# A change to a kernel

A Trainium2 kernel in Tile. Each change is traced through the code before it is run; then its result is given, and at the end why.

## The inputs

From the reference program:

~~~python
D_MODEL = 1024
BATCH = 1
SEQ = 256
DEPTH = 1
GRID_W = 64
CTX_LEN = 256
N_HEADS = 4
D_KEY = D_MODEL // 2
D_VAL = D_MODEL
HEAD_K = D_KEY // N_HEADS
HEAD_V = D_VAL // N_HEADS
DECAY_RANK = 16
DECAY_TAU = 16.0
CHUNK = 64
D_CONV = D_MODEL
CONV_W = 3
D_FF = ((-(-8 * D_MODEL // 3)) + 255) // 256 * 256
EPS = 1e-6
IN_SPLITS = (D_KEY, D_KEY, D_VAL, D_VAL, 2 * DECAY_RANK, D_CONV, D_CONV, D_CONV, D_MODEL, D_MODEL)
N_IN = sum(IN_SPLITS)
Q_BLOCK = 128
D_FF_2 = 2816
FFN_RES_WEIGHT = 0.5
ADA_SUBLAYERS = 3
ADA_WIDTH = ADA_SUBLAYERS * 3 * D_MODEL
MLA_HEADS = 8
MLA_Q_RANK = 256
MLA_KV_RANK = 128
MLA_NOPE = 64
MLA_ROPE = 32
MLA_V = 64
ROPE_THETA = 10000.0
CA_HEADS = 8
CA_HEAD_DIM = 64
CA_LEFT_CHUNKS = 8
CA_BAND = CA_LEFT_CHUNKS + 1
MAX_REL_DIST = 256
CA_WIDTH = CA_HEADS * CA_HEAD_DIM
MLA_OUT_WIDTH = MLA_HEADS * MLA_V
W_IN_COLS = MLA_Q_RANK + MLA_KV_RANK + MLA_ROPE + 3 * CA_WIDTH + 2 * D_MODEL
NEG_INF = -1e30
_drawn_inputs = setup_inputs
def setup_inputs(seed=0):
    out = dict(first_inputs(seed))
    for name, value in second_inputs(seed + 1).items():
        if name != "x":
            out[name + "_2"] = value
    return out
def setup_inputs(seed=0):
    import zlib
    import numpy as np
    out = dict(_drawn_inputs(seed))
    spreads = {}
    factors = {'ctx': 2.909,
     'c_ctx': 4.092,
     'b_ada': 4.261,
     'g_mix': 6.292,
     'w_dec_up': 3.168,
     'b_dec': 38.377,
     'g_head': 64.0,
     'g_ffn': 29.118,
     'g_final': 2.794,
     'mla_q_norm_2': 8.0,
     'mla_kv_norm_2': 3.252,
     'rel_bias_2': 4.617,
     'ffn2_norm_2': 3.999}
    for name, (base, spread) in spreads.items():
        noise = np.random.default_rng([zlib.crc32(name.encode()), seed]).standard_normal(out[name].shape)
        drawn = base * np.exp(spread * noise) if base else spread * noise
        out[name] = __import__('jax').numpy.asarray(drawn.astype(out[name].dtype))
    for name, factor in factors.items():
        out[name] = (out[name] * factor).astype(out[name].dtype)
    return out
~~~

## The kernel

This version passes the check below. Parts that the changes do not touch are left out, as marked.

~~~python
from contextlib import ExitStack
import numpy as np
import concourse.bass as bass
import concourse.tile as tile
from concourse import mybir
from concourse.masks import make_identity
from concourse._compat import with_exitstack
F32 = mybir.dt.float32
F32R = mybir.dt.float32r
BF16 = mybir.dt.bfloat16
I32 = mybir.dt.int32
U8 = mybir.dt.uint8
AF = mybir.ActivationFunctionType
ALU = mybir.AluOpType
ENG = mybir.EngineType
PSUM = bass.MemoryType.PSUM
P = 128
D = 1024
KT = 8
T = 256
NB = 2
F = 2816
FT = F // P
EPS = 1e-6
NPAGES = 14
RECENT = 16
SPARE = 8
HALVES = (slice(0, 512), slice(512, D))
LOOK = 2
AGE = 5
HF = 3
NEG = -1e30
QUEUE = ("f0", "f0", "f0", "f0", "f1", "f1", "gt1", "gt1", "gt2", "gt2", "f1", "f1", "g1", "g1",
         "m2", "m2", "m2", "m2", "g2", "g2", "f2", "f2", "f2", "f2", "g3", "g3")
POINTS = ("v0 v1 v2 v3 cv2 cv3 gb0 gb1 co1 g0 g1 f0i2 f0i4 f0i6 f0i8 f0i10 f0o1 f0o4 "
          "f1i2 f1i4 f1i6 f1i8 f1i10 f1o2 f2i3 f2i5").split()
C_Q, C_K, C_V, C_G, C_DD, C_CB, C_CC, C_CH, C_GA, C_GB = (
    0, 512, 1024, 2048, 3072, 3104, 4128, 5152, 6176, 7200)
C2_LAT, C2_CQ, C2_CK, C2_CV, C2_GA, C2_GB = 0, 416, 928, 1440, 1952, 2976
R_C, R_CC, R_C2, R_GMIX, R_BADA, R_GFFN, R_END = 0, 8, 16, 24, 32, 48, 56
R_ADA, R_WCONV, R_BDEC, R_QN, R_KVN, R_N1, R_MIXN, R_N2, R_END2 = 0, 64, 88, 96, 98, 99, 107, 115, 123
def flat(ap):
    return ap.rearrange("p a b -> p (a b)")
class Buf:
    def __init__(self, ap, page, off, size):
        self.ap, self.page, self.off, self.size = ap, page, off, size
class Page:
    def __init__(self, tile_, kind):
        self.tile, self.kind = tile_, kind
        self.free = [(8, 0, -1000)]
    def take(self, size, piece):
        z, off, stamp = piece
        self.free.remove(piece)
        while z > size:
            z //= 2
            self.free.append((z, off + z, stamp))
        return off
    def give(self, off, size, stamp):
        while size < 8:
            mate = next((f for f in self.free if f[0] == size and f[1] == off ^ size), None)
            if mate is None:
                break
            self.free.remove(mate)
            off &= ~size
            size *= 2
            stamp = max(stamp, mate[2])
        self.free.append((size, off, stamp))
class Arena:
    def __init__(self, pool, n):
        self.pool, self.n, self.open, self.clock, self.spare = pool, n, [], 0, 0
    def get(self, *dims, dt=F32):
        n = 1
        for d in dims:
            n *= d
        size = 1
        while size * 256 < n:
            size *= 2
        self.clock += 1
        found = [(self.clock - p[2] < RECENT, p[0], p[2], i) for i, pg in enumerate(self.open)
                 if pg.kind == dt for p in pg.free if p[0] >= size]
        best = min(found, default=None)
        if best is None or (best[0] and len(self.open) < self.n - self.spare):
            assert len(self.open) < self.n, "arena is full"
            pg = Page(self.pool.tile([P, 2048], dt, tag="page", name="page"), dt)
            self.open.append(pg)
            piece = pg.free[0]
        else:
            pg = self.open[best[3]]
            piece = next(p for p in pg.free if p[0] == best[1] and p[2] == best[2])
        off = pg.take(size, piece)
        ap = pg.tile[:, off * 256:off * 256 + n]
        if len(dims) == 2:
            ap = ap.rearrange("p (a b) -> p a b", a=dims[0])
        elif len(dims) == 3:
            ap = ap.rearrange("p (a b c) -> p a b c", a=dims[0], b=dims[1])
        return Buf(ap, pg, off, size)
    def put(self, *bufs):
        for b in bufs:
            b.page.give(b.off, b.size, self.clock)
            if b.page.free[0][0] == 8:
                self.open.remove(b.page)
def f_(ap):
    return ap.bitcast(F32)
@with_exitstack
def kernel_body(ctx: ExitStack, tc: tile.TileContext, I: dict, out: bass.AP):
    nc = tc.nc
    V, S, G, TE, SP = nc.vector, nc.scalar, nc.gpsimd, nc.tensor, nc.sync
    const = ctx.enter_context(tc.tile_pool(name="const", bufs=1))
    wrp = ctx.enter_context(tc.tile_pool(name="wrp", bufs=3))
    whp = ctx.enter_context(tc.tile_pool(name="whp", bufs=4))
    wlp = ctx.enter_context(tc.tile_pool(name="wlp", bufs=4))
    pgp = ctx.enter_context(tc.tile_pool(name="pgp", bufs=NPAGES))
    smp = ctx.enter_context(tc.tile_pool(name="smp", bufs=24))
    pa = ctx.enter_context(tc.tile_pool(name="pa", bufs=5, space=PSUM))
    pt = ctx.enter_context(tc.tile_pool(name="pt", bufs=3, space=PSUM))
    ar = Arena(pgp, NPAGES)
    def acc_bank():
        return pa.tile([P, 512], F32, tag="a", name="a")
    def tmp_bank():
        return pt.tile([P, 512], F32, tag="t", name="t")
    def small(n):
        return smp.tile([P, 16], F32, tag="s", name="s")[:, :n]
    ident = const.tile([P, P], F32, tag="ident", name="ident")
    make_identity(nc, ident)
    ones = const.tile([P, P], F32, tag="ones", name="ones")
    V.memset(ones, 1.0)
    mhalf = const.tile([P, 16], F32, tag="mhalf", name="mhalf")
    V.memset(mhalf, -0.5)
    sel = const.tile([P, 2], F32, tag="sel", name="sel")
    V.tensor_reduce(sel, ident.rearrange("p (g m) -> p m g", g=4)[:, 0:2, :],
                    axis=mybir.AxisListType.X, op=ALU.add)
    def rows(tile_, r0, src, eng=S):
        eng.dma_start(tile_[r0:r0 + src.shape[0], :], src)
    rows1b, rows2b = ar.get(P), ar.get(P)
    rows1, rows2 = rows1b.ap, rows2b.ap
    x_in = {}
    def load_tokens(m):
        for t in range(NB):
            x_in[m, t] = ar.get(D)
            SP.dma_start(x_in[m, t].ap, I[("x", "ctx")[m]][t * P:(t + 1) * P, :])
    raws = {}
    def load_raws(q):
        for which in (1, 0):
            c0 = (1 - which) * D + q * 256
            raws[which, q] = b = ar.get(KT, 256)
            SP.dma_start(b.ap, I["w_ada"][:, c0:c0 + 256].rearrange("(k p) c -> p k c", p=P))
    wdec = ar.get(2, 512)
    ev = ar.get(512)
    G.memset(wdec.ap, 0.0)
    load_tokens(0)
    rows(rows1, R_C, I["c"])
    rows(rows1, R_CC, I["c_ctx"])
    rows(rows1, R_C2, I["c_2"])
    rows(rows1, R_GMIX, I["g_mix"])
    rows(rows1, R_BADA, I["b_ada"][0:16, :])
    rows(rows1, R_GFFN, I["g_ffn"])
    load_raws(0)
    v1 = const.tile([P, R_END], F32, tag="v1", name="v1")
    v2 = const.tile([P, R_END2], F32, tag="v2", name="v2")
    ps = tmp_bank()
    TE.transpose(ps[:, :R_END], rows1[:R_END, :], ident[:R_END, :R_END])
    V.tensor_copy(v1, ps[:, :R_END])
    def vcol2(r, n=1):
        return v2[:, r:r + n]
    cs1 = const.tile([P, KT, 32], F32, tag="cs1", name="cs1")
    V.memset(cs1, 0.0)
    S.activation(cs1[:, :, 0:1], v1[:, R_C:R_C + 8].unsqueeze(2), AF.Silu)
    S.activation(cs1[:, :, 1:2], v1[:, R_CC:R_CC + 8].unsqueeze(2), AF.Silu)
    cs2 = const.tile([P, KT], F32, tag="cs2", name="cs2")
    S.activation(cs2, v1[:, R_C2:R_C2 + 8], AF.Silu)
    def vcol(r, n=1):
        return v1[:, r:r + n]
    def rstd_of(ss, n, inv):
        ms = small(n)
        V.tensor_scalar(ms, ss, inv, EPS, op0=ALU.mult, op1=ALU.add)
        r = small(n)
        G.tensor_tensor(r, ms, mhalf[:, :n], op=ALU.pow)
        return r
    def normed(src):
        xn = ar.get(D)
        ss = small(1)
        S.activation(xn.ap, src, AF.Square, accum_out=ss)
        r = rstd_of(ss, 1, 1.0 / D)
        V.tensor_scalar(xn.ap[:, :512], src[:, :512], r, None, op0=ALU.mult)
        S.activation(xn.ap[:, 512:], src[:, 512:], AF.Copy, scale=r)
        return xn
    class Act:
        def __init__(self, nk):
            self.h, self.l = ar.get(nk, T, dt=F32R), ar.get(nk, T, dt=F32R)
            self.H, self.L = self.h.ap, self.l.ap
        def drop(self):
            ar.put(self.h, self.l)
        def hs(self, k, sl):
            return self.H[:, k, sl]
        def ls(self, k, sl):
            return self.L[:, k, sl]
    TS = [slice(0, P), slice(P, 2 * P)]
    ALLT = slice(0, T)
    def norm_mod_T(src, t, AB, act):
        xn = normed(src)
        for g in range(2):
# ... lines 202 to 229 left out
        ar.put(xn)
    def split_T(src, t, act):
        nk = src.shape[1] // P
        for g in range(0, nk, 4):
            n = min(4, nk - g)
            ps = tmp_bank().rearrange("p (a b) -> p a b", a=4)
            for j in range(n):
                TE.transpose(ps[:, j, :], src[:, (g + j) * P:(g + j + 1) * P], ident)
            kk = slice(g, g + n)
            S.copy(act.H[:, kk, TS[t]], ps[:, :n, :])
            V.tensor_sub(act.L[:, kk, TS[t]], ps[:, :n, :], f_(act.H[:, kk, TS[t]]))
    plan, made, taken = [], [], [0]
    class Slab:
        def __init__(self, w, r0, nk, c0, n):
            raw = wrp.tile([P, 2048], F32, tag="raw", name="raw")[:, :nk * n]
            SP.dma_start(raw.rearrange("p (k c) -> p k c", k=nk),
                         I[w][r0:r0 + nk * P, c0:c0 + n].rearrange("(k p) c -> p k c", p=P))
            self.raw, self.k0, self.nk = raw, r0 // P, nk
        def split(self):
            raw, nk = self.raw, self.nk
            n = raw.shape[1]
            hi = whp.tile([P, 2048], F32R, tag="hi", name="hi")[:, :n]
            S.copy(hi, raw)
            lo = wlp.tile([P, 2048], F32R, tag="lo", name="lo")[:, :n]
            V.tensor_sub(lo, raw, f_(hi))
            self.H = hi.rearrange("p (k c) -> p k c", k=nk)
            self.L = lo.rearrange("p (k c) -> p k c", k=nk)
    def ahead(n):
        while len(made) < min(len(plan), n):
            made.append(Slab(*plan[len(made)]))
            made[-1].split()
    def take(*spec):
        i = taken[0]
        assert plan[i] == spec, (plan[i], spec)
        ahead(i + 1 + LOOK)
        taken[0] += 1
        s, made[i] = made[i], None
        return s
    def plan_tok(w, c0, n):
        plan.extend((w, r, 4, c0, n) for r in (0, 512))
    def plan_out(w, nk):
        plan.extend((w, i * 2 * P, 2, 0, D) for i in range(nk // 2))
    def plan_ffn(w1, w2):
        for r in (0, 512):
            plan.extend((w1, r, 4, c, 512) for c in (0, F))
        for p in range(2, FT // 2):
            plan.extend((w1, 0, KT, c + p * 256, 256) for c in (0, F))
        plan_out(w2, FT)
# ... lines 278 to 305 left out
    def mm_tok(ps, act, k, t, slab, kk, cs, start, stop):
        xh, xl = act.hs(k, TS[t]), act.ls(k, TS[t])
        wh, wl = slab.H[:, kk, cs], slab.L[:, kk, cs]
        TE.matmul(ps, lhsT=xh, rhs=wh, start=start, stop=False)
        TE.matmul(ps, lhsT=xh, rhs=wl, start=False, stop=False)
        TE.matmul(ps, lhsT=xl, rhs=wh, start=False, stop=stop)
    def mm_col(ps, act, k, slab, kk, cs, start, stop):
        xh, xl = act.hs(k, ALLT), act.ls(k, ALLT)
        wh, wl = slab.H[:, kk, cs], slab.L[:, kk, cs]
        TE.matmul(ps, lhsT=wh, rhs=xh, start=start, stop=False)
        TE.matmul(ps, lhsT=wh, rhs=xl, start=False, stop=False)
        TE.matmul(ps, lhsT=wl, rhs=xh, start=False, stop=stop)
    def proj_cols(act, w, c0, m):
        slab = take(w, 0, KT, c0, m * P)
        ps = acc_bank().rearrange("p (a b) -> p a b", a=2)
        for i in range(m):
            for k in range(KT):
                mm_col(ps[:, i, :], act, k, slab, k, slice(i * P, (i + 1) * P),
                       start=(i == 0 and k == 0), stop=(i == m - 1 and k == KT - 1))
        return ps
    def proj_tok_slab(pss, act, w, r0, c0, n):
        s = take(w, r0, 4, c0, n)
        for kk in range(4):
            for t in range(NB):
                k = s.k0 + kk
                mm_tok(pss[t][:, :n], act, k, t, s, kk, slice(0, n), k == 0, k == KT - 1)
    def proj_tok(act, w, c0, n):
        pss = [acc_bank() for _ in range(NB)]
        for r in (0, 512):
            proj_tok_slab(pss, act, w, r, c0, n)
        return pss
# ... lines 337 to 340 left out
        def go(s, t, halves=HALVES):
            for kk in range(2):
                k = s.k0 + kk
                act, ka = act_of(k)
                for cs in halves:
                    mm_tok(pss[t][cs.start // 512], act, ka, t, s, kk, cs, k == 0, k == nk - 1)
# ... lines 347 to 368 left out
    def ada_acc(w, c0, cs):
        acc = ar.get(512)
        for half in range(2):
            rb = ar.get(4, 512)
            raw = rb.ap
            r0 = half * 512
            SP.dma_start(raw, w[r0:r0 + 512, c0:c0 + 512].rearrange("(k p) c -> p k c", p=P))
            for kk in range(4):
                k = half * 4 + kk
                if k == 0:
                    V.tensor_scalar(acc.ap, raw[:, kk, :], cs[:, k:k + 1], None, op0=ALU.mult)
                else:
                    V.scalar_tensor_tensor(acc.ap, raw[:, kk, :], cs[:, k:k + 1], acc.ap,
                                           op0=ALU.mult, op1=ALU.add)
            ar.put(rb)
        return acc
    cs1v = const.tile([P, KT], F32, tag="cs1v", name="cs1v")
    S.activation(cs1v, v1[:, R_C:R_C + 8], AF.Silu)
    def ada_gate(w, b, c0, cs, half, gate_of, scale):
        acc = ada_acc(w, c0 + half * 512, cs)
        brow = ar.get(512)
        r = (c0 + half * 512) // P
        SP.dma_start(brow.ap[0:1, :], b[r:r + 4, :].rearrange("(o r) c -> o (r c)", o=1))
        V.tensor_add(acc.ap[0:1, :], acc.ap[0:1, :], brow.ap[0:1, :])
        ar.put(brow)
        dst = gate_of()
        def rest():
            ps = tmp_bank()
            TE.matmul(ps, lhsT=ones, rhs=acc.ap, start=True, stop=True)
            S.activation(dst.ap[:, half * 512:half * 512 + 512], ps, AF.Copy, scale=scale)
            ar.put(acc)
        return rest
    def ada_vec(w, c0, cs, half, AB, which, bcol, gcol):
        acc = ada_acc(w, c0 + half * 512, cs)
        def rest():
            ps = tmp_bank()
            for j in range(4):
                TE.matmul(ps[:, j:j + 1], lhsT=acc.ap[:, j * P:(j + 1) * P], rhs=ones[:, 0:1],
                          start=True, stop=True)
            hs = slice(half * 4, half * 4 + 4)
            if which == 1:
                V.tensor_add(AB[:, 1, hs], ps[:, 0:4], bcol[:, hs])
            else:
                tmp = small(4)
                V.tensor_add(tmp, ps[:, 0:4], bcol[:, hs])
                V.scalar_tensor_tensor(AB[:, 0, hs], tmp, 1.0, gcol[:, hs],
                                       op0=ALU.add, op1=ALU.mult)
            ar.put(acc)
        return rest
    def ab_tile(i):
        return const.tile([P, 2, KT], F32, tag=f"ab{i}", name=f"ab{i}")
    jobs = []
    jobs = {}
    def vec_jobs(name, w, c_sh, c_sc, cs, AB, b_sh, b_sc, gcol):
        jobs[name] = []
        for half in range(2):
            jobs[name].append(lambda half=half: ada_vec(w, c_sh, cs, half, AB, 1, b_sh, None))
            jobs[name].append(lambda half=half: ada_vec(w, c_sc, cs, half, AB, 0, b_sc, gcol))
    gate = {}
    def gate_jobs(name, w, b, c0, cs, scale):
        def gate_of():
            if name not in gate:
                gate[name] = ar.get(D)
            return gate[name]
        jobs[name] = [lambda half=half: ada_gate(w, b, c0, cs, half, gate_of, scale)
                      for half in range(2)]
    pending, clock = [], [0]
    def flush(age=0):
        while pending and clock[0] - pending[0][0] >= age:
            pending.pop(0)[1]()
    queue = list(QUEUE)
    def made_all(*names):
        assert not pending and not any(jobs[n] for n in names)
    def at(point, age=2):
        clock[0] += age
        flush(AGE)
        for _ in range(POINTS.count(point)):
            if queue:
                pending.append((clock[0], jobs[queue.pop(0)].pop(0)()))
    AB_f0, AB_f1, AB_m2, AB_f2 = (ab_tile(i) for i in range(4))
    wa, wa2, b1, b2 = I["w_ada"], I["w_ada_2"], I["b_ada"], I["b_ada_2"]
# ... lines 450 to 461 left out
    AB1 = [const.tile([P, 2, KT], F32, tag=f"abs{m}", name=f"abs{m}") for m in range(2)]
    xT = [ar.get(KT, T), ar.get(KT, T)]
    def start_norm(m):
        for t in range(NB):
            x, junk = x_in[m, t].ap, flat(xT[m].ap)[:, t * D:(t + 1) * D]
            ss = small(1)
            S.activation(junk, x, AF.Square, accum_out=ss)
            r = rstd_of(ss, 1, 1.0 / D)
            V.tensor_scalar(x, x, r, None, op0=ALU.mult)
    def start_transpose(m):
        for t in range(NB):
            for g in range(2):
                ps = tmp_bank().rearrange("p (a b) -> p a b", a=4)
                for j in range(4):
                    k = 4 * g + j
                    TE.transpose(ps[:, j, :], x_in[m, t].ap[:, k * P:(k + 1) * P], ident)
                (V.tensor_copy if g else S.copy)(xT[m].ap[:, 4 * g:4 * g + 4, TS[t]], ps)
            ar.put(x_in[m, t])
    def start_gemv(q):
        ps = acc_bank()
        for i, which in enumerate((1, 0)):
            rb = raws[which, q]
            for s in range(2):
                for g in range(4):
                    TE.matmul(ps[32 * g:32 * g + 32, i * 256:i * 256 + 256],
                              lhsT=cs1[:, 4 * s + g, :], rhs=rb.ap[:, 4 * s + g, :],
                              start=(s == 0), stop=(s == 1), tile_position=(0, 32 * g))
            ar.put(rb)
        S.copy(ev.ap, ps)
    def start_ab(q):
        hs = slice(q * 2, q * 2 + 2)
        pv = tmp_bank()[:, 0:8].rearrange("p (a b) -> p a b", a=4)
        for j in range(4):
            TE.matmul(pv[:, j, :], lhsT=ev.ap[:, j * P:(j + 1) * P], rhs=sel,
                      start=True, stop=True)
        for m in range(2):
            V.tensor_add(AB1[m][:, 1, hs], pv[:, 0:2, m], vcol(R_BADA + 2 * q, 2))
            tmp = small(2)
            V.tensor_add(tmp, pv[:, 2:4, m], vcol(R_BADA + 8 + 2 * q, 2))
            V.scalar_tensor_tensor(AB1[m][:, 0, hs], tmp, 1.0, vcol(R_GMIX + 2 * q, 2),
                                   op0=ALU.add, op1=ALU.mult)
    def start_modulate(q, ms=(0, 1)):
        for m in ms:
            for k in (2 * q, 2 * q + 1):
                S.activation(hT[m].H[:, k, :], xT[m].ap[:, k, :], AF.Identity,
                             bias=AB1[m][:, 1, k:k + 1], scale=AB1[m][:, 0, k:k + 1])
                V.tensor_scalar(xT[m].ap[:, k, :], xT[m].ap[:, k, :], AB1[m][:, 0, k:k + 1],
                                AB1[m][:, 1, k:k + 1], op0=ALU.mult, op1=ALU.add)
                V.tensor_sub(hT[m].L[:, k, :], xT[m].ap[:, k, :], f_(hT[m].H[:, k, :]))
    def late_loads():
        rows(rows2, R_ADA, I["b_ada"][24:40, :], SP)
        for i in range(3):
            rows(rows2, R_ADA + 16 + 16 * i, I["b_ada_2"][24 * i:24 * i + 16, :], SP)
        rows(rows2, R_WCONV, I["w_conv"], SP)
        rows(rows2, R_BDEC, I["b_dec"], SP)
        rows(rows2, R_QN, I["mla_q_norm_2"], SP)
        rows(rows2, R_KVN, I["mla_kv_norm_2"], SP)
        rows(rows2, R_N1, I["ffn1_norm_2"], SP)
        rows(rows2, R_MIXN, I["mix_norm_2"], SP)
        rows(rows2, R_N2, I["ffn2_norm_2"], SP)
        SP.dma_start(wdd.ap, I["w_in"][:, C_DD:C_DD + 32].rearrange("(k p) c -> p k c", p=P))
        for g in range(4):
            for d in range(2):
                r0 = 32 * g + 16 * d
                SP.dma_start(wdec.ap[r0:r0 + 16, d, :], I["w_dec_up"][d])
    with tc.manual_schedule(engines={ENG.PE, ENG.Activation, ENG.DVE}):
        slabs = []
        def load_k(q):
            if q:
                load_raws(q)
            slabs.append(Slab("w_in", q * 256, 2, C_K, 512))
        load_k(0)
        load_tokens(1)
# ... lines 535 to 537 left out
        def k_tile(k, ms=(0, 1)):
            w = slabs[k // 2]
            for m in ms:
                for i, (wp, xp) in enumerate(((w.H, hT[m].H), (w.H, hT[m].L), (w.L, hT[m].H))):
                    for h in range(4):
                        TE.matmul(psk[h][:, m, :], lhsT=wp[:, k % 2, h * P:(h + 1) * P],
                                  rhs=xp[:, k, :], start=(k == 0 and m == 0 and i == 0),
                                  stop=(k == KT - 1 and m == 1 and i == 2))
# ... lines 546 to 550 left out
        hT = [Act(KT), Act(KT)]
# ... lines 552 to 577 left out
        ahead(2)
        wdd = ar.get(KT, 32)
        late_loads()
        k_tile(5, (1,))
# ... lines 582 to 584 left out
    for h in range(4):
        S.copy(kT[1].ap[:, h, :], psk[h][:, 1, :])
        V.tensor_copy(kT[0].ap[:, h, :], psk[h][:, 0, :])
    psd = acc_bank().rearrange("p (a b) -> p a b", a=2)
    for s in range(2):
        for mi, m in enumerate((1, 0)):
            for part in range(2):
                for g in range(4):
                    k = 4 * s + g
                    src = (hT[m].hs if part == 0 else hT[m].ls)(k, ALLT)
                    TE.matmul(psd[32 * g:32 * g + 32, mi, :], lhsT=wdd.ap[:, k, :], rhs=f_(src),
                              start=(s == 0 and mi == 0 and part == 0),
                              stop=(s == 1 and mi == 1 and part == 1),
                              tile_position=(0, 32 * g))
    ps = tmp_bank()
    TE.transpose(ps[:, :R_END2], rows2[:R_END2, :], ident[:R_END2, :R_END2])
    V.tensor_copy(v2, ps[:, :R_END2])
    ar.put(rows1b, rows2b, ev)
    ddT = ar.get(2, T)
    V.tensor_copy(ddT.ap, psd)
    ar.put(wdd)
    ar.put(*xT)
    ar.spare = SPARE
    msk = const.tile([P, 2, NB, P], U8, tag="msk", name="msk")
    mf = ar.get(2, P)
    G.memset(mf.ap, 1.0)
    G.affine_select(out=mf.ap[:, 0, :], in_=mf.ap[:, 0, :], compare_op=ALU.is_ge, fill=0.0,
                    base=0, pattern=[[1, P]], channel_multiplier=-1)
    G.affine_select(out=mf.ap[:, 1, :], in_=mf.ap[:, 1, :], compare_op=ALU.is_ge, fill=0.0,
                    base=0, pattern=[[-1, P]], channel_multiplier=1)
    G.memset(mf.ap[0:64, :, 64:128], 0.0)
    G.memset(mf.ap[64:128, :, 0:64], 0.0)
    for d in range(2):
        G.tensor_copy(msk[:, d], mf.ap[:, d:d + 1, :].to_broadcast([P, NB, P]))
    ar.put(mf)
    rst = []
    for d in range(2):
        b = ar.get(4, 64)
        G.memset(b.ap, 1.0)
        G.memset(b.ap[:, :, 63 * d:63 * d + 1], 0.0)
        rst.append(b)
    zero = const.tile([P, 512], BF16, tag="zero", name="zero")
    G.memset(zero, 0.0)
    onesr = ar.get(T)
    G.memset(onesr.ap, 1.0)
    vt = [ar.get(NB, D), ar.get(NB, D)]
    oss = const.tile([P, 8], F32, tag="oss", name="oss")
    ITAU = 1.0 / 16.0
    laT, kdc, S0, head = {}, {}, {}, {}
    def hcols(h):
        return slice(h * T, (h + 1) * T)
    def gla_decay(hs):
        tms = {}
        with tc.manual_schedule(engines={mybir.EngineType.Activation}):
            gla_decay_(hs, tms)
    def gla_decay_(hs, tms):
        for h in hs:
            for d in range(2):
                psz = tmp_bank()
                TE.matmul(psz, lhsT=wdec.ap[:, d, h * P:(h + 1) * P], rhs=flat(ddT.ap),
                          start=True, stop=True)
                bd = vcol2(R_BDEC + d * 4 + h)
                tm, mn = ar.get(512), ar.get(512)
                S.activation(tm.ap, psz, AF.Abs, bias=bd)
                V.tensor_scalar(mn.ap, psz, bd, 0.0, op0=ALU.add, op1=ALU.min)
                S.activation(tm.ap, tm.ap, AF.Exp, scale=-1.0)
                tms[d, h] = tm, mn
        for tm, _ in tms.values():
            S.activation(tm.ap, tm.ap, AF.Ln, bias=1.0)
        for (d, h), (tm, mn) in tms.items():
            laT[d, h], E = ar.get(T), ar.get(T)
            V.tensor_sub(laT[d, h].ap, mn.ap[:, T:], tm.ap[:, T:])
            V.tensor_sub(tm.ap[:, :T], mn.ap[:, :T], tm.ap[:, :T])
            lc = tm.ap
            if d == 0:
                V.memset(E.ap[:, T - 1:T], 0.0)
                V.tensor_tensor_scan(E.ap[:, T - 2::-1], onesr.ap[:, 1:], lc[:, T - 1:0:-1],
                                     0.0, op0=ALU.mult, op1=ALU.add)
            else:
                V.memset(E.ap[:, 0:1], 0.0)
                V.tensor_tensor_scan(E.ap[:, 1:], onesr.ap[:, 1:], lc[:, :T - 1],
                                     0.0, op0=ALU.mult, op1=ALU.add)
            S.activation(E.ap, E.ap, AF.Exp, scale=ITAU)
            V.tensor_mul(E.ap, E.ap, kT[1].ap[:, h, :])
            kdc[d, h] = E
            ar.put(tm, mn)
    def gla_context(h):
        ps = tmp_bank().rearrange("p (a b) -> p a b", a=4)
        for d in range(2):
            for t in range(NB):
                TE.transpose(ps[:, 2 * d + t, :], kdc[d, h].ap[:, TS[t]], ident)
        kc = ar.get(4, P)
        S.copy(kc.ap, ps)
        ps = tmp_bank().rearrange("p (a b) -> p a b", a=2)
        for d in range(2):
            ar.put(kdc[d, h])
# ... lines 681 to 712 left out
    def gla_scores(h):
# ... lines 714 to 721 left out
        TE.matmul(psf, lhsT=zero[:, :P], rhs=zero, start=True, stop=False)
        pss = psf.rearrange("p (d a b) -> p d a b", d=2, a=2)
        for d in range(2):
            e1, e2 = flat(g[d][0].ap), flat(g[d][1].ap)
            for t in range(NB):
                for c in range(4):
                    j0, c0 = 32 * c, 64 * (c // 2)
                    i0, i1 = (c0, c0 + 64) if c % 2 == d else (j0, j0 + 32)
                    TE.matmul(pss[j0:j0 + 32, d, t, i0:i1],
                              lhsT=e2[:, t * P + j0:t * P + j0 + 32],
                              rhs=e1[:, t * P + i0:t * P + i1],
                              start=False, stop=(d == 1 and t == 1), tile_position=(0, j0))
        g["sm"] = sm = ar.get(2, NB, P)
        G.memset(sm.ap, 0.0)
        V.copy_predicated(sm.ap, msk, pss)
        V.tensor_add(sm.ap[:, 0], sm.ap[:, 0], sm.ap[:, 1])
        for d in range(2):
            ar.put(*g[d][:3])
    def gla_states(h):
        g = head[h]
        g["St"] = {}
        for d in range(2):
            order = (0, 1, 2, 3) if d == 0 else (3, 2, 1, 0)
            st = {order[0]: S0[d, h]}
            bank = None
            for i in range(3):
                n = order[i]
                o = 64 * (n % 2)
                if i % 2 == 0:
                    bank = tmp_bank().rearrange("p (a b) -> p a b", a=2)
                TE.matmul(bank[:, i % 2, :], lhsT=g["kds"].ap[o:o + 64, 2 * d + n // 2, :],
                          rhs=vt[0].ap[o:o + 64, n // 2, hcols(h)], start=True, stop=True)
                st[order[i + 1]] = ar.get(T)
                V.scalar_tensor_tensor(st[order[i + 1]].ap, st[n].ap, g[d][4][:, n:n + 1],
                                       bank[:, i % 2, :], op0=ALU.mult, op1=ALU.add)
            g["St"][d] = st
        ar.put(g["kds"])
    def gla_outputs(h):
        g = head[h]
        for t in range(NB):
            po = tmp_bank()[:, 0:T]
            TE.matmul(po, lhsT=g["sm"].ap[:, 0, t, :], rhs=vt[0].ap[:, t, hcols(h)],
                      start=True, stop=False)
            for d in range(2):
                for i in range(2):
                    n = 2 * t + i
                    TE.matmul(po[64 * i:64 * i + 64, :], lhsT=g[d][3].ap[:, n, :],
                              rhs=g["St"][d][n].ap, start=False, stop=(d == 1))
            S.copy(o_all.ap[:, t, hcols(h)], po)
            junk = ar.get(T)
            S.activation(junk.ap, po, AF.Square, accum_out=oss[:, t * 4 + h:t * 4 + h + 1])
            ar.put(junk)
        ar.put(g["sm"], g[0][3], g[1][3], *g["St"][0].values(), *g["St"][1].values())
    for c in range(2):
        pss = [acc_bank() for _ in range(4)]
        for r in (0, 512):
            s = take("w_in", r, 4, C_V + c * 512, 512)
            at(f"v{2 * c + r // 512}")
            for kk in range(4):
                k = s.k0 + kk
                for i in range(4):
                    m, t = (1, i) if i < 2 else (0, i - 2)
                    mm_tok(pss[i], hT[m], k, t, s, kk, slice(0, 512), k == 0, k == KT - 1)
                if kk == 1 and c == 1:
                    gla_context(r // 512)
            if r == 0:
                gla_decay((2 * c, 2 * c + 1))
        for i in range(4):
            m, t = (1, i) if i < 2 else (0, i - 2)
            (S.copy if i % 2 else V.tensor_copy)(vt[m].ap[:, t, c * 512:c * 512 + 512], pss[i])
    ar.put(wdec, ddT, onesr)
    hT[1].drop()
    hx = hT[0]
    qT = ar.get(4, T)
    for j in range(2):
        ps = proj_cols(hx, "w_in", C_Q + j * 256, 2)
        gla_context(2 + j)
        S.activation(qT.ap[:, 2 * j:2 * j + 2, :], ps, AF.Copy, scale=float(P) ** -0.5)
    ar.put(kT[1], vt[1])
    o_all = ar.get(NB, D)
    side = []
    stages = (gla_factors, gla_scores, gla_states, gla_outputs)
    for i in range(2 * 4 + 3):
        for j, st in reversed(list(enumerate(stages))):
            if (i - j) % 2 == 0 and 0 <= (i - j) // 2 < 4:
                side.append(lambda st=st, h=(i - j) // 2: st(h))
    def step():
        if side:
            side.pop(0)()
# ... lines 811 to 850 left out
    def conv_done(t, pss):
        for c in range(2):
            cs = slice(c * 512, c * 512 + 512)
            V.tensor_mul(yc.ap[:, t, cs], yc.ap[:, t, cs], pss[c])
# ... lines 855 to 887 left out
    def gla_done(t, pss):
        for c in range(2):
            cs = slice(c * 512, c * 512 + 512)
            V.tensor_mul(sga.ap[:, t, cs], sga.ap[:, t, cs], pss[c])
            V.tensor_add(sga.ap[:, t, cs], sga.ap[:, t, cs], yc.ap[:, t, cs])
        split_T(sga.ap[:, t, :], t, mg)
# ... lines 894 to 897 left out
    def residual(t, pss, gate):
        tmp = ar.get(D)
        for c in range(2):
            cs = slice(c * 512, c * 512 + 512)
            V.tensor_mul(tmp.ap[:, cs], pss[c], gate.ap[:, cs])
            V.tensor_add(xr[t][:, cs], xr[t][:, cs], tmp.ap[:, cs])
        ar.put(tmp)
# ... lines 905 to 909 left out
    def mix_done(t, pss):
        made_all("f0", "gt1")
        residual(t, pss, gate["gt1"])
        if t == 0:
            state["h"] = Act(KT)
        norm_mod_T(xr[t], t, AB_f0, state["h"])
# ... lines 916 to 918 left out
    def ffn(h, w1, w2, done, name):
        m = [[ar.get(2, T, dt=F32R), ar.get(2, T, dt=F32R)] for _ in range(FT // 2)]
        class M:
            def __init__(self, hb, lb):
                self.H, self.L = hb.ap, lb.ap
            def hs(self, k, sl):
                return self.H[:, k, sl]
            def ls(self, k, sl):
                return self.L[:, k, sl]
        ms = [M(a, b) for a, b in m]
# ... lines 929 to 966 left out
    def ffn0_done(t, pss):
        made_all("f1", "gt2")
        residual(t, pss, gate["gt2"])
        junk = ar.get(D)
        ss = small(1)
        S.activation(junk.ap, xr[t], AF.Square, accum_out=ss)
        ar.put(junk)
        r = rstd_of(ss, 1, 1.0 / D)
        V.scalar_tensor_tensor(xr[t], xr[t], r, gfb.ap, op0=ALU.mult, op1=ALU.mult)
        if t == 0:
            state["h"] = Act(KT)
        norm_mod_T(xr[t], t, AB_f1, state["h"])
    ffn(state["h"], "w_ffn_in", "w_ffn_out", ffn0_done, "f0")
    ar.put(gate["gt2"], gfb)
    def ffn1_done(t, pss):
        made_all("m2", "g1")
        residual(t, pss, gate["g1"])
        if t == 0:
            state["h"] = Act(KT)
        norm_mod_T(xr[t], t, AB_m2, state["h"])
# ... lines 987 to 989 left out
    posi = const.tile([P, NB], I32, tag="posi", name="posi")
    SP.dma_start(posi, I["positions_2"].rearrange("o (b p) -> p (o b)", p=P))
    invf = const.tile([P, 16], F32, tag="invf", name="invf")
# ... lines 993 to 995 left out
    rot = const.tile([P, 3, NB, 16], F32, tag="rot", name="rot")
# ... lines 997 to 999 left out
    MAGIC = 12582912.0
# ... lines 1001 to 1008 left out
    S.activation(cos_, ang, AF.Sin, scale=0.5)
# ... lines 1010 to 1014 left out
    kpe = const.tile([P, NB, 32], F32, tag="kpe", name="kpe")
    sl_l, sl_v = [None, None], [None, None]
    def rope(dst, src, t, nh, shape):
        c = cos_[:, t:t + 1, :].to_broadcast([P, nh, 16])
        s = sin_[:, t:t + 1, :].to_broadcast([P, nh, 16])
        tm = ar.get(4, nh, 16)
        x1, x2 = src[:, :, 0:16], src[:, :, 16:32]
        V.tensor_mul(tm.ap[:, 0], x1, c)
        V.tensor_mul(tm.ap[:, 1], x2, s)
        V.tensor_mul(tm.ap[:, 2], x1, s)
        V.tensor_mul(tm.ap[:, 3], x2, c)
        V.tensor_sub(dst[:, :, 0:16], tm.ap[:, 0], tm.ap[:, 1])
        V.tensor_add(dst[:, :, 16:32], tm.ap[:, 2], tm.ap[:, 3])
        ar.put(tm)
    for t in range(NB):
        psl, psv = acc_bank(), acc_bank()
        for half in range(2):
# ... lines 1032 to 1050 left out
        ps = tmp_bank().rearrange("p (a b) -> p a b", a=4)
# ... lines 1052 to 1085 left out
        for src, dst in ((qc, qmT), (kc, kmT)):
# ... lines 1087 to 1097 left out
    def rel_bias_tile(h):
        b = ar.get(T)
        SP.dma_start(b.ap, bass.AP(I["rel_bias_2"].tensor, h * 513 + 129, [[1, P], [1, T]]))
        G.memset(b.ap[0:64, 0:64], NEG)
        return b
# ... lines 1103 to 1105 left out
    banks = {}
# ... lines 1107 to 1115 left out
        ps = tmp_bank()
# ... lines 1117 to 1136 left out
    def att_transpose(a):
        ps = tmp_bank()
        for i in range(3):
            TE.transpose(ps[:, i * P:(i + 1) * P], a["s"].ap[:, i * P:(i + 1) * P], ident)
        ar.put(a["s"])
        a["pT"] = ar.get(384)
        S.copy(a["pT"].ap, ps[:, :384])
# ... lines 1144 to 1146 left out
        j, r0 = h // 2, 64 * (h % 2)
# ... lines 1148 to 1196 left out
    def branch(w, act, done):
        slabs = [take(w, 0, 4, c * 512, 512) for c in range(2)]
        for t in range(NB):
            for c in range(2):
                ps = acc_bank()
                for k in range(4):
                    mm_tok(ps, act, k, t, slabs[c], k, slice(0, 512), k == 0, k == 3)
                done(t, c, ps)
    def b_done(t, c, ps):
        v = sig[1].ap[:, t, c * 512:c * 512 + 512]
        V.tensor_mul(v, v, ps)
    def a_done(t, c, ps):
        cs = slice(c * 512, c * 512 + 512)
        v = sig[0].ap[:, t, cs]
        V.tensor_mul(v, v, ps)
        V.tensor_add(v, v, sig[1].ap[:, t, cs])
        if c == 1:
            split_T(sig[0].ap[:, t, :], t, mg2)
# ... lines 1215 to 1219 left out
    def mix2_done(t, pss):
        made_all("f2", "g2")
        residual(t, pss, gate["g2"])
        if t == 0:
            state["h"] = Act(KT)
        norm_mod_T(xr[t], t, AB_f2, state["h"])
# ... lines 1226 to 1248 left out
        for eng, cs in zip((SP, S), HALVES):
            eng.dma_start(out[t * P:(t + 1) * P, cs], y.ap[:, cs])
    ffn(state["h"], "ffn2_w_in_2", "ffn2_w_out_2", ffn2_done, "f2")
_LAYOUT = {
# ... lines 1253 to 1258 left out
    "ffn1_norm_2": (8, 128), "ffn1_w_in_2": (1024, 5632), "ffn1_w_out_2": (2816, 1024),
    "mix_norm_2": (8, 128), "w_in_2": (1024, 4000), "mla_q_norm_2": (2, 128),
    "mla_w_uq_2": (256, 768), "mla_kv_norm_2": (1, 128), "mla_w_ukv_2": (128, 1024),
    "rel_bias_2": (8, 513), "w_branch_a_2": (512, 1024), "w_branch_b_2": (512, 1024),
    "w_out_2": (1024, 1024), "ffn2_norm_2": (8, 128), "ffn2_w_in_2": (1024, 5632),
    "ffn2_w_out_2": (2816, 1024), "final_norm_2": (1, 1024),
}
def _arrays(inputs):
    res = {}
    for name, shape in _LAYOUT.items():
        a = np.asarray(inputs[name])
        if name == "rel_bias_2":
            a = a[0].T
        res[name] = np.ascontiguousarray(a.reshape(shape))
    res["inv_freq"] = (np.float32(10000.0) ** (-np.arange(0, 32, 2, dtype=np.float32)
                                               / np.float32(32))).reshape(1, 16)
    return res
def kernel(**inputs):
    import concourse.bacc as _bacc
    from concourse.bass_utils import run_bass_kernel_spmd as _run
    nc = _bacc.Bacc("TRN2", target_bir_lowering=False, num_devices=1)
    arrays = {f"in_{k}_dram": a for k, a in _arrays(inputs).items()}
    aps = {}
    for k, a in arrays.items():
        aps[k[3:-5]] = nc.dram_tensor(k, a.shape, mybir.dt.from_np(a.dtype),
                                      kind="ExternalInput").ap()
    out = nc.dram_tensor("out_0_dram", (256, 1024), F32, kind="ExternalOutput").ap()
    with tile.TileContext(nc) as tc:
        kernel_body(tc, aps, out)
    r = _run(nc, [arrays], core_ids=[0])
    return r.results[0]["out_0_dram"].reshape(1, 256, 1024)
~~~

## The check

Each version is built for the chip and then run in the instruction-level simulator with its race detector on. The run must end, and the outputs must be finite and agree with the reference within bounds. A version can fail by a data race, a semaphore race, a deadlock, NaN or inf, wrong values, a read of memory that it has not written, or a refusal by the build. The simulator fills memory that was never written with NaN and refuses most reads of bytes that still belong to an earlier tile. Tile gives a tile its slot at its first write; tiles of one tag take their slots in the order in which the code first writes them, while other ready work may be reordered; a deadlock over slots is found when the kernel is built.

## Change 1, to the kernel above

~~~diff
--- before.py
+++ after.py
@@ -29,11 +29,12 @@
 LOOK = 2
 AGE = 5
 HF = 3
+STATES = ((0, 0, 0, 0), (1, 3, 1, 0), (1, 2, 0, 1), (0, 1, 2, 0), (0, 2, 1, 1), (1, 1, 2, 1))
 NEG = -1e30
 QUEUE = ("f0", "f0", "f0", "f0", "f1", "f1", "gt1", "gt1", "gt2", "gt2", "f1", "f1", "g1", "g1",
          "m2", "m2", "m2", "m2", "g2", "g2", "f2", "f2", "f2", "f2", "g3", "g3")
-POINTS = ("v0 v1 v2 v3 cv2 cv3 gb0 gb1 co1 g0 g1 f0i2 f0i4 f0i6 f0i8 f0i10 f0o1 f0o4 "
-          "f1i2 f1i4 f1i6 f1i8 f1i10 f1o2 f2i3 f2i5").split()
+POINTS = ("v0 v1 v2 v3 cv2 cv3 gb0 gb1 co1 g0 g1 f0i2 f0i4 f0i6 f0i8 f0i10 f0o1 f0o4 f1i2 "
+          "f1i4 f1i6 f1i8 f1i10 f1o2 f2i3 f2i5").split()
 C_Q, C_K, C_V, C_G, C_DD, C_CB, C_CC, C_CH, C_GA, C_GB = (
     0, 512, 1024, 2048, 3072, 3104, 4128, 5152, 6176, 7200)
 C2_LAT, C2_CQ, C2_CK, C2_CV, C2_GA, C2_GB = 0, 416, 928, 1440, 1952, 2976
@@ -122,17 +123,21 @@
         return smp.tile([P, 16], F32, tag="s", name="s")[:, :n]
     ident = const.tile([P, P], F32, tag="ident", name="ident")
     make_identity(nc, ident)
-    ones = const.tile([P, P], F32, tag="ones", name="ones")
-    V.memset(ones, 1.0)
+    onesr = const.tile([P, P], F32R, tag="onesr", name="onesr")
+    V.memset(f_(onesr), 1.0)
     mhalf = const.tile([P, 16], F32, tag="mhalf", name="mhalf")
     V.memset(mhalf, -0.5)
+    fold = const.tile([P, P], F32, tag="fold", name="fold")
+    for g in range(4):
+        rs = slice(32 * g, 32 * g + 32)
+        G.tensor_copy(fold[rs, :].rearrange("p (a b) -> p a b", a=4),
+                      ident[rs, rs].unsqueeze(1).to_broadcast([32, 4, 32]))
     sel = const.tile([P, 2], F32, tag="sel", name="sel")
     V.tensor_reduce(sel, ident.rearrange("p (g m) -> p m g", g=4)[:, 0:2, :],
                     axis=mybir.AxisListType.X, op=ALU.add)
-    def rows(tile_, r0, src, eng=S):
-        eng.dma_start(tile_[r0:r0 + src.shape[0], :], src)
     rows1b, rows2b = ar.get(P), ar.get(P)
     rows1, rows2 = rows1b.ap, rows2b.ap
+    S.dma_start(rows1[:R_END, :], I["rows1"])
     x_in = {}
     def load_tokens(m):
         for t in range(NB):
@@ -148,12 +153,6 @@
     ev = ar.get(512)
     G.memset(wdec.ap, 0.0)
     load_tokens(0)
-    rows(rows1, R_C, I["c"])
-    rows(rows1, R_CC, I["c_ctx"])
-    rows(rows1, R_C2, I["c_2"])
-    rows(rows1, R_GMIX, I["g_mix"])
-    rows(rows1, R_BADA, I["b_ada"][0:16, :])
-    rows(rows1, R_GFFN, I["g_ffn"])
     load_raws(0)
     v1 = const.tile([P, R_END], F32, tag="v1", name="v1")
     v2 = const.tile([P, R_END2], F32, tag="v2", name="v2")
@@ -382,6 +381,12 @@
                                            op0=ALU.mult, op1=ALU.add)
             ar.put(rb)
         return acc
+    def in_two(acc):
+        hi, lo = ar.get(512, dt=F32R), ar.get(512, dt=F32R)
+        S.copy(hi.ap, acc.ap)
+        V.tensor_sub(lo.ap, acc.ap, f_(hi.ap))
+        ar.put(acc)
+        return hi, lo
     cs1v = const.tile([P, KT], F32, tag="cs1v", name="cs1v")
     S.activation(cs1v, v1[:, R_C:R_C + 8], AF.Silu)
     def ada_gate(w, b, c0, cs, half, gate_of, scale):
@@ -391,33 +396,34 @@
         SP.dma_start(brow.ap[0:1, :], b[r:r + 4, :].rearrange("(o r) c -> o (r c)", o=1))
         V.tensor_add(acc.ap[0:1, :], acc.ap[0:1, :], brow.ap[0:1, :])
         ar.put(brow)
+        parts = in_two(acc)
         dst = gate_of()
         def rest():
             ps = tmp_bank()
-            TE.matmul(ps, lhsT=ones, rhs=acc.ap, start=True, stop=True)
+            for i, part in enumerate(parts):
+                TE.matmul(ps, lhsT=onesr, rhs=part.ap, start=(i == 0), stop=(i == 1))
             S.activation(dst.ap[:, half * 512:half * 512 + 512], ps, AF.Copy, scale=scale)
-            ar.put(acc)
+            ar.put(*parts)
         return rest
     def ada_vec(w, c0, cs, half, AB, which, bcol, gcol):
         acc = ada_acc(w, c0 + half * 512, cs)
         def rest():
-            ps = tmp_bank()
+            ps = tmp_bank().rearrange("p (a b) -> p a b", a=4)
             for j in range(4):
-                TE.matmul(ps[:, j:j + 1], lhsT=acc.ap[:, j * P:(j + 1) * P], rhs=ones[:, 0:1],
-                          start=True, stop=True)
+                TE.transpose(ps[:, j, :], acc.ap[:, j * P:(j + 1) * P], ident)
             hs = slice(half * 4, half * 4 + 4)
+            tmp = small(4)
+            V.tensor_reduce(tmp, ps, axis=mybir.AxisListType.X, op=ALU.add)
             if which == 1:
-                V.tensor_add(AB[:, 1, hs], ps[:, 0:4], bcol[:, hs])
+                V.tensor_add(AB[:, 1, hs], tmp, bcol[:, hs])
             else:
-                tmp = small(4)
-                V.tensor_add(tmp, ps[:, 0:4], bcol[:, hs])
+                V.tensor_add(tmp, tmp, bcol[:, hs])
                 V.scalar_tensor_tensor(AB[:, 0, hs], tmp, 1.0, gcol[:, hs],
                                        op0=ALU.add, op1=ALU.mult)
             ar.put(acc)
         return rest
     def ab_tile(i):
         return const.tile([P, 2, KT], F32, tag=f"ab{i}", name=f"ab{i}")
-    jobs = []
     jobs = {}
     def vec_jobs(name, w, c_sh, c_sc, cs, AB, b_sh, b_sc, gcol):
         jobs[name] = []
@@ -509,16 +515,7 @@
                                 AB1[m][:, 1, k:k + 1], op0=ALU.mult, op1=ALU.add)
                 V.tensor_sub(hT[m].L[:, k, :], xT[m].ap[:, k, :], f_(hT[m].H[:, k, :]))
     def late_loads():
-        rows(rows2, R_ADA, I["b_ada"][24:40, :], SP)
-        for i in range(3):
-            rows(rows2, R_ADA + 16 + 16 * i, I["b_ada_2"][24 * i:24 * i + 16, :], SP)
-        rows(rows2, R_WCONV, I["w_conv"], SP)
-        rows(rows2, R_BDEC, I["b_dec"], SP)
-        rows(rows2, R_QN, I["mla_q_norm_2"], SP)
-        rows(rows2, R_KVN, I["mla_kv_norm_2"], SP)
-        rows(rows2, R_N1, I["ffn1_norm_2"], SP)
-        rows(rows2, R_MIXN, I["mix_norm_2"], SP)
-        rows(rows2, R_N2, I["ffn2_norm_2"], SP)
+        SP.dma_start(rows2[:R_END2, :], I["rows2"])
         SP.dma_start(wdd.ap, I["w_in"][:, C_DD:C_DD + 32].rearrange("(k p) c -> p k c", p=P))
         for g in range(4):
             for d in range(2):
@@ -588,21 +585,25 @@
     psd = acc_bank().rearrange("p (a b) -> p a b", a=2)
     for s in range(2):
         for mi, m in enumerate((1, 0)):
-            for part in range(2):
-                for g in range(4):
-                    k = 4 * s + g
-                    src = (hT[m].hs if part == 0 else hT[m].ls)(k, ALLT)
-                    TE.matmul(psd[32 * g:32 * g + 32, mi, :], lhsT=wdd.ap[:, k, :], rhs=f_(src),
-                              start=(s == 0 and mi == 0 and part == 0),
-                              stop=(s == 1 and mi == 1 and part == 1),
-                              tile_position=(0, 32 * g))
+            for g in range(4):
+                k = 4 * s + g
+                TE.matmul(psd[32 * g:32 * g + 32, mi, :], lhsT=wdd.ap[:, k, :],
+                          rhs=xT[m].ap[:, k, :], start=(s == 0 and mi == 0),
+                          stop=(s == 1 and mi == 1), tile_position=(0, 32 * g))
     ps = tmp_bank()
     TE.transpose(ps[:, :R_END2], rows2[:R_END2, :], ident[:R_END2, :R_END2])
     V.tensor_copy(v2, ps[:, :R_END2])
     ar.put(rows1b, rows2b, ev)
-    ddT = ar.get(2, T)
-    V.tensor_copy(ddT.ap, psd)
-    ar.put(wdd)
+    dsum, ddT, wds = ar.get(512), ar.get(512, dt=F32R), ar.get(2, 512, dt=F32R)
+    V.tensor_copy(dsum.ap, flat(psd))
+    ps = tmp_bank()
+    TE.matmul(ps, lhsT=fold, rhs=dsum.ap, start=True, stop=True)
+    S.copy(ddT.ap, ps)
+    S.copy(wds.ap, wdec.ap)
+    for rs in (slice(32, 64), slice(96, P)):
+        V.tensor_sub(ddT.ap[rs], ps[rs], f_(ddT.ap[rs]))
+    V.tensor_sub(wds.ap[64:], wdec.ap[64:], f_(wds.ap[64:]))
+    ar.put(wdd, dsum, wdec)
     ar.put(*xT)
     ar.spare = SPARE
     msk = const.tile([P, 2, NB, P], U8, tag="msk", name="msk")
@@ -625,8 +626,8 @@
         rst.append(b)
     zero = const.tile([P, 512], BF16, tag="zero", name="zero")
     G.memset(zero, 0.0)
-    onesr = ar.get(T)
-    G.memset(onesr.ap, 1.0)
+    ones_t = ar.get(T)
+    G.memset(ones_t.ap, 1.0)
     vt = [ar.get(NB, D), ar.get(NB, D)]
     oss = const.tile([P, 8], F32, tag="oss", name="oss")
     ITAU = 1.0 / 16.0
@@ -641,7 +642,7 @@
         for h in hs:
             for d in range(2):
                 psz = tmp_bank()
-                TE.matmul(psz, lhsT=wdec.ap[:, d, h * P:(h + 1) * P], rhs=flat(ddT.ap),
+                TE.matmul(psz, lhsT=wds.ap[:, d, h * P:(h + 1) * P], rhs=ddT.ap,
                           start=True, stop=True)
                 bd = vcol2(R_BDEC + d * 4 + h)
                 tm, mn = ar.get(512), ar.get(512)
@@ -658,11 +659,11 @@
             lc = tm.ap
             if d == 0:
                 V.memset(E.ap[:, T - 1:T], 0.0)
-                V.tensor_tensor_scan(E.ap[:, T - 2::-1], onesr.ap[:, 1:], lc[:, T - 1:0:-1],
+                V.tensor_tensor_scan(E.ap[:, T - 2::-1], ones_t.ap[:, 1:], lc[:, T - 1:0:-1],
                                      0.0, op0=ALU.mult, op1=ALU.add)
             else:
                 V.memset(E.ap[:, 0:1], 0.0)
-                V.tensor_tensor_scan(E.ap[:, 1:], onesr.ap[:, 1:], lc[:, :T - 1],
+                V.tensor_tensor_scan(E.ap[:, 1:], ones_t.ap[:, 1:], lc[:, :T - 1],
                                      0.0, op0=ALU.mult, op1=ALU.add)
             S.activation(E.ap, E.ap, AF.Exp, scale=ITAU)
             V.tensor_mul(E.ap, E.ap, kT[1].ap[:, h, :])
@@ -739,22 +740,21 @@
             ar.put(*g[d][:3])
     def gla_states(h):
         g = head[h]
-        g["St"] = {}
-        for d in range(2):
-            order = (0, 1, 2, 3) if d == 0 else (3, 2, 1, 0)
-            st = {order[0]: S0[d, h]}
-            bank = None
-            for i in range(3):
-                n = order[i]
-                o = 64 * (n % 2)
-                if i % 2 == 0:
-                    bank = tmp_bank().rearrange("p (a b) -> p a b", a=2)
-                TE.matmul(bank[:, i % 2, :], lhsT=g["kds"].ap[o:o + 64, 2 * d + n // 2, :],
-                          rhs=vt[0].ap[o:o + 64, n // 2, hcols(h)], start=True, stop=True)
-                st[order[i + 1]] = ar.get(T)
-                V.scalar_tensor_tensor(st[order[i + 1]].ap, st[n].ap, g[d][4][:, n:n + 1],
-                                       bank[:, i % 2, :], op0=ALU.mult, op1=ALU.add)
-            g["St"][d] = st
+        order = ((0, 1, 2, 3), (3, 2, 1, 0))
+        banks = [tmp_bank().rearrange("p (a b) -> p a b", a=2) for _ in range(3)]
+        grow = {}
+        for i, (d, n, bank, half) in enumerate(STATES):
+            o = 64 * (n % 2)
+            grow[d, n] = banks[bank][:, half, :]
+            TE.matmul(grow[d, n], lhsT=g["kds"].ap[o:o + 64, 2 * d + n // 2, :],
+                      rhs=vt[0].ap[o:o + 64, n // 2, hcols(h)], start=True, stop=True)
+        g["St"] = {d: {order[d][0]: S0[d, h]} for d in range(2)}
+        for i in range(3):
+            for d in range(2):
+                st, n = g["St"][d], order[d][i]
+                b = st[order[d][i + 1]] = ar.get(T)
+                V.scalar_tensor_tensor(b.ap, st[n].ap, g[d][4][:, n:n + 1], grow[d, n],
+                                       op0=ALU.mult, op1=ALU.add)
         ar.put(g["kds"])
     def gla_outputs(h):
         g = head[h]
@@ -789,7 +789,7 @@
         for i in range(4):
             m, t = (1, i) if i < 2 else (0, i - 2)
             (S.copy if i % 2 else V.tensor_copy)(vt[m].ap[:, t, c * 512:c * 512 + 512], pss[i])
-    ar.put(wdec, ddT, onesr)
+    ar.put(wds, ddT, ones_t)
     hT[1].drop()
     hx = hT[0]
     qT = ar.get(4, T)
@@ -1270,6 +1270,12 @@
         if name == "rel_bias_2":
             a = a[0].T
         res[name] = np.ascontiguousarray(a.reshape(shape))
+    b, b2 = res["b_ada"], res["b_ada_2"]
+    res["rows1"] = np.concatenate([res["c"], res["c_ctx"], res["c_2"], res["g_mix"], b[0:16],
+                                   res["g_ffn"]])
+    res["rows2"] = np.concatenate([b[24:40], b2[0:16], b2[24:40], b2[48:64], res["w_conv"],
+                                   res["b_dec"], res["mla_q_norm_2"], res["mla_kv_norm_2"],
+                                   res["ffn1_norm_2"], res["mix_norm_2"], res["ffn2_norm_2"]])
     res["inv_freq"] = (np.float32(10000.0) ** (-np.arange(0, 32, 2, dtype=np.float32)
                                                / np.float32(32))).reshape(1, 16)
     return res
~~~

### Trace

1. Hunks in order.
- `STATES` added; `POINTS` re-wrapped, same 26 tokens.
- `ones` (F32) replaced by `onesr` (F32R const); new const `fold` [128,128]; `rows` removed; one DMA fills `rows1[:56]`.
- Six `rows1` DMAs removed.
- `in_two`: two F32R arena buffers of 512.
- `ada_gate`: two accumulating matmuls into a `pt` bank (tag "t"); `ada_vec`: four transposes and a reduce.
- `late_loads`: one DMA fills `rows2[:123]`.
- `psd` reads `xT`; new `dsum`, `ddT` (F32R), `wds` (F32R), a `fold` matmul in tag "t".
- Arena `onesr` renamed `ones_t`; `psz` reads `wds`, `ddT`.
- `gla_states`: three "t" banks at once.
- `ar.put` list; host concatenations.

2. Do the host rows match the offsets? rows1: 8+8+8+8+16+8 = 56 = `R_END`, starts 0, 8, 16, 24, 32, 48. rows2: 16×4 = 64 = `R_WCONV`, then 24 (3×1024/128) gives 88, 8 (2×512/128) gives 96, 2 gives 98, 1 gives 99, then 107, 115, 123 = `R_END2`. The removed loop read `b_ada_2[24*i:24*i+16]` = 0:16, 24:40, 48:64, the slices now concatenated. `kernel` declares a DRAM tensor per key of `arrays`, so `I["rows1"]` and `I["rows2"]` exist. The transposes read exactly the rows written. The removed DMAs carried only Tile-made waits, which now attach to the single DMA.

3. `onesr` is written by `V.memset(f_(onesr), 1.0)`, an F32 view of an F32R tile, and first read as `lhsT=onesr` in the `gt1` gate's `rest()`. Are the bytes written? All 128×128 hold 1.0, exact in any rounding. Is the operand legal? `Act`, `Slab.split` and `in_two` write through the F32R-typed pattern (`S.copy(hi, raw)`, `V.tensor_sub(lo, raw, f_(hi))`) and use `f_` only on reads. This memset is the one printed writer whose output is typed F32 while a matmul consumes the bytes as F32R. The Trainium skill, DMA: Bandwidth & Descriptors, states that a float32r destination always counts as a cast, even from float32 data, so F32R is a produced format rather than a relabelling. The memset performs no such conversion. Whether the build enforces this on matmul operands the Trainium skill does not say; the mismatch itself is on the printed lines and independent of schedule.

4. Do the removed `ones` or the renamed `onesr` have readers left? In the printed code both old `ones` readers are replaced and both scans use `ones_t`. Lines 450-461, 681-721 and others are left out; they are not guessed at.

5. `fold`. g=0: `fold[0:32]` viewed [32,4,32] gets `ident[0:32,0:32]` four times; g=3 uses partitions 96:128, `ident[96:128,96:128]`. So `fold[p,m]` = 1 when p%32 = m%32. Source and destination are SBUF, on the same partitions, legal for GpSimd; Tile orders them after `make_identity`. All four quadrants are written before the matmul.

6. `psd`. Who writes `xT`? `start_modulate` overwrites `xT[m].ap[:, k, :]` in place with scale and bias, the value that H+L represents; the old rhs needed every k modulated for L too. `ar.put(*xT)` comes after. Flags: (s=0, mi=0) starts each quadrant g=0..3, columns 0:256. (0,1) has start false on columns 256:512, bits cleared by the start over the bank and quadrant, so it overwrites. s=1 accumulates k=4..7. Both operands are F32. Every element of the bank is written before `V.tensor_copy(dsum.ap, flat(psd))`.

7. Decay split. `ps[m,:]` = Σ over quadrants of `dsum[32g + m%32]`, the full dd repeated in each quadrant. `ddT` becomes hi in rows 0:32 and 64:96, lo in 32:64 and 96:128. `wdec` holds the same [32, 2, 512] block in each quadrant (memset zero plus `r0 = 32*g+16*d`); `wds` becomes hi in 0:64, lo in 64:128. The contraction gives hi·hi + whi·dlo + wlo·dhi + lo·lo, the full product. The in-place subtracts read their own elements; one PSUM input only; `wdec.ap[64:]` and `wds.ap[64:]` start in one quadrant. `ps` is read by ScalarE then VectorE, chained through `ddT`. All writers of `ddT` and `wds` are F32R-typed. `wdec` is put once here, and the later put names `wds`.

8. Arena. `ddT` and `wds` need 2+4 units of an F32R page while `hT` fills four F32R pages of 8 units each, so a new page is likely; `ar.spare` is still 0. Is `len(self.open) < 14` then? Known live: four F32R pages, two for `xT`, kT 8 units, `wdec` 4, `wdd` 1, `dsum` 2; about nine to eleven with fragmentation. `in_two` adds 4 F32R units per pending gate and frees 2 F32 units early. The peak in the FFN depends on left-out lines and cannot be formed. Const growth is 512 bytes per partition for `fold`.

9. `ada_gate` order: `in_two` puts `acc` after its two readers are traced; reuse within the page tile is tracked by Tile. Matmul i=0 starts, i=1 accumulates, K=128, N=512, one bank. The sum over partitions of hi+lo equals the old result.

10. `ada_vec`: `ps[p,j,q]` = `acc[q, 128j+p]`; the reduce over X sums q, giving [128,4], the old column sums. Four F32 transposes fill the bank fully with no accumulation. `tmp` is written before both branches use it.

11. `gla_states`, by hand. Needed: d=0 n=0,1,2; d=1 n=3,2,1. `STATES` supplies (0,0)→bank0 half0, o=0; (1,3)→bank1 half0, o=64; (1,2)→bank0 half1, o=0; (0,1)→bank2 half0, o=64; (0,2)→bank1 half1, o=0; (1,1)→bank2 half1, o=64. All six keys exist and no half is reused. Does one bank take two row tiles? Bank 0 has o=0 twice, bank 2 o=64 twice, bank 1 has o=64 then o=0. Between those two bank-1 writes lie (1,2) on rows 0:64 and (0,1) on rows 64:128. The Trainium skill, TensorE: Matmul & The Clock Gate, states that matmuls start and end in program order and overlap only across row groups; (0,1) shares the row tile of (1,3), which separates the bank-1 pair. Whether the detector credits that is open, so a bank conflict stays possible. Each matmul has start and stop, so cleared bits harm nothing.

12. Slots: three banks take all of `pt`, first written in order 0, 1, 2. Each needs an earlier "t" tile released. Printed users consume their bank before returning; `gla_scores`, `gla_factors` and the callers of `step` are partly left out. The readers depend only on `S0`, `g[d][4]` and the six matmuls, so no cycle shows. Chain: i=0 makes st[1] and st[2], i=2 makes st[3] and st[0]; four states per direction reach `gla_outputs`.

13. Weighing. Values, indices and initial writes trace correctly. Two concerns remain: the F32-typed write feeding an F32R matmul operand (step 3), met at build and on every schedule if enforced, and the bank-1 row-tile pair (step 11), met only at run time and only possibly. Arena exhaustion would also appear at build. The forecast is a refusal by the build at the `lhsT=onesr` matmul, with a pass as the next likeliest outcome.

Verdict before the run: the build refuses it (chance of passing: 40 in 100).

### Result

The version failed with a data race.

~~~text
PsumBankConflict: PSUM bank conflict (core 0): PE WRITE(t_1429) and the earlier PE WRITE(t_1429) both use PSUM bank 5, partitions 0-31, and nothing orders them: the earlier instruction is PE instruction #775 and engine PE is only synchronized with PE instructions through #725. PSUM collision: two Tensor Engine matmuls from different row tiles (stationary operands at SBUF partitions 64 and 0, tiling mode 64x128) write the same PSUM bank quadrant (partitions 0-127 and 0-127) without ordering. The PE array runs different row tiles of one tiling mode concurrently; on trn2 this is NRT error 1004 (PSUM_COLLISION) at 4 or more fp32 columns per matmul and silently wrong sums at 1-2 columns.
Prior Instruction I-1432 :  PE Matmult wait:S[DVE_49]>=199 out=[dt.float32@t_1429_set:[[512, 128], [1, 256]]] in=[dt.float32@page_692_set+132096:[[2048, 64], [1, 256]], dt.float32@page_1337_set+132480:[[2048, 64], [1, 128]]] start_tensor_calc=True stop_tensor_calc=True tile_size=(64, 128) tile_position=(64, 0) 
Current Instruction I-1435 :  PE Matmult out=[dt.float32@t_1429_set+256:[[512, 128], [1, 256]]] in=[dt.float32@page_692_set+1024:[[2048, 64], [1, 256]], dt.float32@page_1337_set+1152:[[2048, 64], [1, 128]]] start_tensor_calc=True stop_tensor_calc=True tile_size=(64, 128) tile_position=(0, 0)  update:S[PE_49]+=2
~~~

## Trying a fix

Step 11 found this pair: I-1432 is (1, 3) at row position 64 in half 0 of t_1429, and I-1435 is (0, 2) at position 0 in half 1 (`+256`). The repair needs a completed wait between them; VectorE's read of (1, 3) supplies it without a fourth bank.

~~~diff
--- before.py
+++ after.py
@@ -30,5 +30,5 @@
 AGE = 5
 HF = 3
-STATES = ((0, 0, 0, 0), (1, 3, 1, 0), (1, 2, 0, 1), (0, 1, 2, 0), (0, 2, 1, 1), (1, 1, 2, 1))
+STATES = ((0, 0, 0, 0), (1, 3, 1, 0), (1, 2, 0, 1), (0, 1, 2, 0), (1, 1, 2, 1), (0, 2, 1, 1))
 NEG = -1e30
 QUEUE = ("f0", "f0", "f0", "f0", "f1", "f1", "gt1", "gt1", "gt2", "gt2", "f1", "f1", "g1", "g1",
@@ -744,9 +744,11 @@
         banks = [tmp_bank().rearrange("p (a b) -> p a b", a=2) for _ in range(3)]
         grow = {}
-        for i, (d, n, bank, half) in enumerate(STATES):
+        def grow_state(d, n, bank, half):
             o = 64 * (n % 2)
             grow[d, n] = banks[bank][:, half, :]
             TE.matmul(grow[d, n], lhsT=g["kds"].ap[o:o + 64, 2 * d + n // 2, :],
                       rhs=vt[0].ap[o:o + 64, n // 2, hcols(h)], start=True, stop=True)
+        for spec in STATES[:5]:
+            grow_state(*spec)
         g["St"] = {d: {order[d][0]: S0[d, h]} for d in range(2)}
         for i in range(3):
@@ -756,4 +758,6 @@
                 V.scalar_tensor_tensor(b.ap, st[n].ap, g[d][4][:, n:n + 1], grow[d, n],
                                        op0=ALU.mult, op1=ALU.add)
+            if i == 0:
+                grow_state(*STATES[5])
         ar.put(g["kds"])
     def gla_outputs(h):
~~~

Banks 0 and 2 each keep one row tile. In bank 1 the matmul for (0, 2) now follows the VectorE read of (1, 3), so Tile's same-bank edge makes TensorE wait, as in the version before the change. All six keys are ready before their reads, and three slots still suffice. TensorE's wait closes no visible cycle. The remaining risk is a later fault in left-out lines or the F32R paths, which this stop may have hidden. Chance of passing: 85 in 100.

The patched version passed the check.

The pass confirms that a VectorE read of `(1, 3)` before the `(0, 2)` matmul orders the bank-1 pair, and that three "t" banks suffice; the patched version was not run on a chip. It cures the fault: Tile's same-bank wait really separates the two row tiles. It gives up part of the hoist, since five matmuls now precede the reads and the sixth, `grow_state(*STATES[5])`, waits for the read of `(1, 3)`.

## Why change 1 failed

The rule is in the Trainium skill, PSUM — Partial Sum Buffer: different row tiles must not write one bank at once, and software must order them. Before the change `V.scalar_tensor_tensor` read `bank[:, i % 2, :]` between the two matmuls that shared a bank, so Tile's same-bank ordering chained them. That page reports error 1004 for such collisions on trn2; whether this pair, with two matmuls between, overlaps on a chip is not run.

The trace in hindsight. Step 11 found the pair, then discounted it: "(0,1) shares the row tile of (1,3), which separates the bank-1 pair." It took queue order for ordering. "Overlap only across row groups" misreads the cited page, which says that of LDWEIGHTS and states that one matmul's drain overlaps the next one's fill. The printed loop shows no cross-engine access between the six matmuls. Listing the waits lost with the removed block would have shown the VectorE read that stood between the old pair.

Step 3 stretched a DMA cast rule to a VectorE memset while admitting that enforcement was unknown. The patched version keeps `V.memset(f_(onesr), 1.0)` and `lhsT=onesr`, so the build accepts them. Step 13 ranked that guess above a documented rule broken on printed lines. The counts in steps 1, 2 and 11 hold on recount.

To carry over. When a change regroups matmuls whose operands start at different partitions, list the row tile of every write per PSUM bank and quadrant. Two writes to one bank quadrant from different row tiles of one tiling mode need a semaphore chain or an explicit drain between them, or separate PSUM tiles; matmuls issued in between do not count as ordering.
